# A change to a kernel

A Trainium2 kernel in raw Bass. Each change is traced through the code before it is run; then its result is given, and at the end why.

## The inputs

From the reference program:

~~~python
D_MODEL = 1024
BATCH = 1
SEQ = 256
DEPTH = 2
CTX_LEN = 256
GRID_W = 64
N_DIR = 2
N_BRANCH = 3
BRANCH_WIDTH = 512
RMS_EPS = 1e-6
NEG_INF = -1e30
RWKV_HEAD = 64
RWKV_HEADS = BRANCH_WIDTH // RWKV_HEAD
RWKV_DECAY_LORA = 64
RWKV_A_LORA = 64
RWKV_V_LORA = 32
RWKV_G_LORA = 128
RWKV_LNX_EPS = 64e-5
NA_HEAD = 64
NA_HEADS = BRANCH_WIDTH // NA_HEAD
NA_WIN_R = 8
NA_WIN_C = 16
NA_QC = 16
NA_BAND = NA_QC + NA_WIN_C
NA_NCB = GRID_W // NA_QC
MLSTM_HEADS = 4
MLSTM_DQK = 64
MLSTM_DV = BRANCH_WIDTH // MLSTM_HEADS
MLSTM_CHUNK = 64
GATE_CAP = 15.0
ROPE_ROT = MLSTM_DQK // 4
ROPE_BASE = 10000.0
N_EXPERTS = 64
TOP_K = 8
N_GROUPS = 8
TOPK_GROUPS = 4
D_EXPERT = 128
D_SHARED = 256
ROUTED_SCALE = 2.5
RWKV_COLS = 3 * BRANCH_WIDTH + N_DIR * RWKV_DECAY_LORA + N_DIR * RWKV_A_LORA + RWKV_G_LORA
NA_COLS = 3 * BRANCH_WIDTH
MLSTM_QK = MLSTM_HEADS * MLSTM_DQK
MLSTM_COLS = 2 * MLSTM_QK + 2 * BRANCH_WIDTH + 2 * N_DIR * MLSTM_HEADS
GATE_COLS = N_BRANCH * D_MODEL
~~~

The reference program's inputs, by name, type and shape:

~~~text
x: float32 [1, 256, 1024]
c: float32 [1, 1024]
ctx: float32 [1, 256, 1024]
c_ctx: float32 [1024]
w_ada: float32 [2, 1024, 6144]
b_ada: float32 [2, 6144]
norm1_g: float32 [2, 1024]
norm2_g: float32 [2, 1024]
w_in: float32 [2, 1024, 8080]
rw_mu: float32 [2, 1920]
rw_w0: float32 [2, 2, 512]
rw_w2: float32 [2, 2, 64, 512]
rw_a0: float32 [2, 2, 512]
rw_a2: float32 [2, 2, 64, 512]
rw_k_k: float32 [2, 512]
rw_k_a: float32 [2, 512]
rw_r_k: float32 [2, 8, 64]
rw_g2: float32 [2, 128, 512]
rw_lnx_g: float32 [2, 512]
rw_lnx_b: float32 [2, 512]
rw_v0: float32 [1, 512]
rw_v1: float32 [1, 512, 32]
rw_v2: float32 [1, 32, 512]
na_qn_g: float32 [2, 64]
na_kn_g: float32 [2, 64]
na_rpb: float32 [2, 8, 15, 31]
ml_i_bias: float32 [2, 2, 4]
ml_f_bias: float32 [2, 2, 4]
ml_norm_g: float32 [2, 512]
w_branch: float32 [2, 3, 512, 1024]
w_out: float32 [2, 1024, 1024]
moe_router: float32 [2, 1024, 64]
moe_bias: float32 [2, 64]
moe_w_gate: float32 [2, 64, 1024, 128]
moe_w_up: float32 [2, 64, 1024, 128]
moe_w_down: float32 [2, 64, 128, 1024]
sh_w_gate: float32 [2, 1024, 256]
sh_w_up: float32 [2, 1024, 256]
sh_w_down: float32 [2, 256, 1024]
~~~

## The kernel

This version passes the check below. Parts that the changes do not touch are left out, as marked.

~~~python
from contextlib import ExitStack
import numpy as np
import concourse.bass as bass
from concourse import mybir
F32 = mybir.dt.float32
U32 = mybir.dt.uint32
ALU = mybir.AluOpType
ACT = mybir.ActivationFunctionType
AX = mybir.AxisListType
P = 128
D = 1024
KD = D // P
SEQ = 256
CTX = 256
T = CTX + SEQ
DEPTH = 2
C = 512
KC = C // P
GRID_W = 64
HD = 64
HEADS = C // HD
L = 64
# ... lines 23 to 26 left out
E_ROUTED = 64
# ... lines 28 to 45 left out
R_T, K_T, V_T, WD_T, AD_T, GD_T, GATE_T = 0, 4, 8, 12, 13, 14, 15
NQ_T, NK_T, MQ_T, MK_T, MO_T = 0, 4, 8, 10, 12
PAR = {}
def _par_layout():
    at = 0
# ... lines 51 to 59 left out
    at = 0
# ... lines 61 to 69 left out
def constants():
    c = np.zeros((P, NCST), np.float32)
    def put(name, a):
        at, n = CST[name]
# ... lines 74 to 82 left out
    inv = (np.float32(10000.0) ** (-np.arange(16, dtype=np.float32) / np.float32(16))).astype(np.float32)
# ... lines 84 to 117 left out
    def __init__(self, sem, base=0):
        self.sem = sem
        self.base = base
    def at(self, n):
        return self.base + n
# ... lines 123 to 142 left out
    def cst(self, name, rows=P):
        at, n = CST[name]
        return self.cst_sb[0:rows, at:at + n]
    def par(self, l, name, rows=P):
        at, n = PAR[name]
# ... lines 148 to 153 left out
    at, g = {2: (1, "n1"), 3: (1, "n1"), 8: (4, "n2"), 9: (4, "n2")}[b]
    for s in range(2):
        last = dve.scalar_tensor_tensor(
            out=k.mod[:, l, s, b * 4:(b + 1) * 4], in0=k.mod[:, l, s, b * 4:(b + 1) * 4], scalar=1.0,
            in1=k.par(l, g)[:, b * 4 - at * KD:(b + 1) * 4 - at * KD], op0=ALU.add, op1=ALU.mult)
# ... lines 159 to 176 left out
        last = pe.matmul(out, k.gate_ring[:, v % k.slots, c], h[:, c], start=c == 0, stop=c == KD - 1)
    if c1 == KD:
        last.then_inc(k.ahead_done.sem, 1)
def gate_out(act, k, v, src):
    act.wait_ge(k.ahead_done.sem, k.ahead_done.at(v + 1))
    act.activation(k.gates[:, v], src, ACT.Copy).then_inc(k.ahead_out.sem, 1)
# ... lines 183 to 190 left out
def stage_start(nc, k, x, h, pr):
# ... lines 192 to 197 left out
    with ExitStack() as ctx:
        tmp = ctx.enter_context(nc.sbuf_tensor("start_tmp", [P, KD, T], F32))
# ... lines 200 to 205 left out
        ps = ctx.enter_context(nc.psum_tensor("mod_ps", [P, 2, 512], F32))
# ... lines 207 to 209 left out
        with nc.Block(no_gpsimd_drain=True) as block:
# ... lines 211 to 222 left out
            def _(act):
# ... lines 224 to 230 left out
                for j in range(ADA_FIRST):
                    act.wait_ge(block_done.sem, block_done.at(j + 1))
                    if j >= 2:
                        act.wait_ge(turned.sem, turned.at(j - 1))
                    act.activation(row[:, j % 2], ps[:, j % 2, 0:P], ACT.Copy).then_inc(row_out.sem, 1)
# ... lines 236 to 241 left out
            def _(pe):
# ... lines 243 to 249 left out
                def turn(j):
                    pe.wait_ge(row_out.sem, row_out.at(j + 1))
                    pe.transpose(psT[:, j, 0:P], row[:, j % 2], k.cst("ident")).then_inc(turned.sem, 1)
# ... lines 253 to 263 left out
            def _(dve):
# ... lines 265 to 272 left out
                for b in range(ADA_FIRST):
                    dve.wait_ge(turned.sem, turned.at(b + 1))
# ... lines 275 to 307 left out
def stage_norm(nc, k, l, x, h, t0, rt, xg, more_xg, sw):
# ... lines 309 to 314 left out
    M = len(segments) * E_ROUTED
    psScore, psBias = rt.bank[:, 1, 0:N], rt.bank[:, 0, 0:1]
    BY_DVE = 2
    with ExitStack() as ctx:
        tmp = ctx.enter_context(nc.sbuf_tensor(f"norm_tmp{l}", [P, KD, T], F32))
# ... lines 320 to 322 left out
        ps = ctx.enter_context(nc.psum_tensor(f"norm_ps{l}", [P, 512], F32))
        def parts(c):
            for s in range(2):
                if s * CTX >= t0:
                    cols = slice(s * CTX, (s + 1) * CTX)
                    yield (h[:, c, cols], tmp[:, c, cols], k.mod[:, l, s, 4 * KD + c:4 * KD + c + 1],
                           k.mod[:, l, s, 3 * KD + c:3 * KD + c + 1])
        with nc.Block(no_gpsimd_drain=True) as block:
            @block.sync
            def _(sp):
# ... lines 333 to 336 left out
                sp.dma_start(xg[:, 1:], xg[:, 0:1].broadcast_to([P, ROWS_AHEAD[l] - 3, D])).then_inc(k.cleared.sem, 16)
                sp.dma_start(more_xg, xg[:, 0:1].broadcast_to([P, 2, D])).then_inc(k.cleared.sem, 16)
# ... lines 339 to 364 left out
            def _(dve):
# ... lines 366 to 393 left out
                for j, half in enumerate(halves):
                    cols = slice(j * CTX, (j + 1) * CTX)
# ... lines 396 to 435 left out
def stage_projection(nc, k, l, h, pr, pn, vna, vml):
# ... lines 437 to 460 left out
        before = units[:len(pair_of)]
# ... lines 462 to 473 left out
    with ExitStack() as ctx:
        def sb(name, shape):
            return ctx.enter_context(nc.sbuf_tensor(f"win_{name}{l}", shape, F32))
        ps = ctx.enter_context(nc.psum_tensor(f"win_ps{l}", [P, NB, 512], F32))
        if NA:
            psA = ctx.enter_context(nc.psum_tensor(f"win_psA{l}", [P, 512], F32))
# ... lines 480 to 516 left out
        with nc.Block(no_gpsimd_drain=True) as block:
            @block.sync
            def _(sp):
                def load_ada(a):
                    if a >= 2:
                        sp.wait_ge(ada_summed.sem, ada_summed.at(a - 1))
                    src = k.d_ada[ada[a][0], ada[a][1]].rearrange("p (k n) -> p k n", k=KD)
                    for i in range(2):
                        sp.dma_start(halves[a % 2][i], src[:, i * HK:(i + 1) * HK]).then_inc(ada_in[a % 2].sem, 16)
# ... lines 526 to 589 left out
            def _(act):
                def row_out(a):
# ... lines 592 to 594 left out
                    act.activation(row[:, a % 2], psA[:, 0:P], ACT.Copy).then_inc(ada_out.sem, 1)
                for u, (pair, j, m) in enumerate(units):
                    q, n = first_done[u], 4 * j + m
                    act.wait_ge(done.sem, done.at(q + 1))
                    if pair:
                        if pair_of[u] >= 2:
                            act.wait_ge(taken.sem, taken.at(pair_of[u] - 1))
                        act.activation(p1[:, pair_of[u] % 2], ps[:, q % NB, 0:256], ACT.Copy).then_inc(act_out.sem, 1)
# ... lines 603 to 609 left out
            def _(dve):
# ... lines 611 to 659 left out
                if NA:
# ... lines 661 to 663 left out
                    dve.memset(psA[:], 0.0).then_inc(zeroed.sem, 1)
                else:
                    token_sums()
                for u, (pair, j, m) in enumerate(units):
                    p, q, n = pair_of[u], first_done[u], 4 * j + m
                    if pair:
                        own, one = tmp[:, p % 2], p1[:, p % 2]
# ... lines 671 to 681 left out
                        dve.tensor_tensor(own[:, 0], product("p6"), one, ALU.add).then_inc(dve_out.sem, 1)
                        dve.drain()
                        dve.memset(k.scratch[:, 0:1], 0.0).then_inc(taken.sem, 1)
                        dve.tensor_tensor(own[:, 1], product("p7"), own[:, 0], ALU.add).then_inc(dve_out.sem, 1)
# ... lines 686 to 715 left out
def stage_attention(nc, k, l, pn, vna, h1):
# ... lines 717 to 719 left out
    NU = len(units)
# ... lines 721 to 731 left out
    with ExitStack() as ctx:
# ... lines 733 to 756 left out
        with nc.Block(no_gpsimd_drain=True) as block:
# ... lines 758 to 772 left out
            def _(act):
                for i in range(NP):
                    act.activation(ksq[:, i], pn[:, NK_T + i], ACT.Square).then_inc(sq_done.sem, 1)
# ... lines 776 to 793 left out
                def turned_out(v):
                    for e in range(2):
# ... lines 796 to 799 left out
                        act.activation(pt[:, e, 0:n], psT[:, e, 0:n], ACT.Copy).then_inc(pt_out.sem, 1)
# ... lines 801 to 942 left out
def stage_mlstm(nc, k, l, pr, pn, vml, h1):
# ... lines 944 to 954 left out
    with ExitStack() as ctx:
# ... lines 956 to 981 left out
        psA = pp("psA", [P, 3, 512])
# ... lines 983 to 999 left out
        def sources(j, d):
            own = range(2) if j < 2 else range(2, 4)
            return [i for i in range(2) if j >= 2] + [i for i in own if (i <= j if d == 0 else i >= j)]
        with nc.Block(no_gpsimd_drain=True) as block:
# ... lines 1004 to 1022 left out
            def _(act):
# ... lines 1024 to 1047 left out
                for u, (h, d) in enumerate(units):
                    row = d * 4 + h
                    def diagonal(i):
                        act.wait_ge(arg_done.sem, arg_done.at(u + 1))
                        n, cols = w_at(i, i)
                        return act.activation(w[:, d, n, cols], arg[:, d, i * P:(i + 1) * P], ACT.Exp,
                                              bias=gT[:, i, row:row + 1])
                    def full(i, j):
                        n, cols = w_at(i, j)
# ... lines 1057 to 1061 left out
                    act.activation(bs[:, d, c0:T], psB[:, c0:T], ACT.Copy).then_inc(bs_done.sem, 1)
# ... lines 1063 to 1086 left out
            def _(dve):
# ... lines 1088 to 1114 left out
                def argue(u):
                    h, d = units[u]
                    dve.wait_ge(bs_done.sem, bs_done.at(u + 1))
                    dve.tensor_tensor(arg[:, d, c0:T].rearrange("p (j n) -> p j n", n=P),
                                      bs[:, d, c0:T].rearrange("p (j n) -> p j n", n=P),
                                      tri[:, d].unsqueeze(1).broadcast_to([P, NQ, P]), ALU.add).then_inc(arg_done.sem, 1)
# ... lines 1121 to 1173 left out
            def _(pe):
# ... lines 1175 to 1187 left out
                for i in range(6):
                    src = g[:, i * P:(i + 1) * P] if i < 4 else gc[:, (i - 4) * P:(i - 3) * P]
                    last = pe.transpose(psN[:, 0, i * 8:(i + 1) * 8], src, k.cst("ident", 8)[:, 0:8])
# ... lines 1191 to 1198 left out
                def scores(h):
# ... lines 1200 to 1203 left out
                    for i in range(2):
                        pe.matmul(psA[:, i, c0:T], pn[r:r + HD, kt, i * P:(i + 1) * P], pn[r:r + HD, qt, c0:T],
                                  start=True, stop=True)
                    for i in range(2):
                        last = pe.matmul(psA[:, 2, i * SEQ:(i + 1) * SEQ],
                                         pn[r:r + HD, kt, CTX + i * P:CTX + (i + 1) * P], pn[r:r + HD, qt, CTX:T],
                                         start=True, stop=True)
                    last.then_inc(qk_done.sem, 1)
                def mix(u):
# ... lines 1213 to 1215 left out
                    for j in TILES:
                        pe.wait_ge(pw_done.sem, pw_done.at(NG * u + (2 if j < 2 else NG)))
                        own = sources(j, d)
                        for i in own:
                            n, cols = w_at(i, j)
                            last = pe.matmul(num[:, j // 2, j % 2], pw[:, d, n, cols], vml[:, i, h],
                                             start=i == own[0], stop=i == own[-1])
# ... lines 1223 to 1247 left out
def stage_rwkv_features(nc, k, l, pr, pn, sg, aa, kk, ka, g, h):
# ... lines 1249 to 1272 left out
    with ExitStack() as ctx:
        def sb(name, shape):
            return ctx.enter_context(nc.sbuf_tensor(f"rf_{name}{l}", shape, F32))
# ... lines 1276 to 1279 left out
        reset = pn[:, NK_T + 2:NK_T + 4].rearrange("p a t -> p (a t)")[:, 0:T // L * (L + 1)].rearrange(
# ... lines 1281 to 1288 left out
        ps = ctx.enter_context(nc.psum_tensor(f"rf_ps{l}", [P, 4, 512], F32))
# ... lines 1290 to 1298 left out
        with nc.Block(no_gpsimd_drain=True) as block:
# ... lines 1300 to 1320 left out
            def _(act):
                def own(i):
# ... lines 1323 to 1326 left out
                def job(n):
# ... lines 1328 to 1333 left out
                    elif kind == "a":
                        last = act.activation(aa[:, d, c], ps[:, n % 4], ACT.Sigmoid,
                                              bias=k.par(l, "a0")[:, d * KC + c:d * KC + c + 1])
                    elif kind == "v1":
                        last = act.activation(low[:], ps[0:32, n % 4], ACT.Copy)
# ... lines 1339 to 1342 left out
                for i in range(4):
                    own(i)
# ... lines 1345 to 1347 left out
                for i in range(4, FIRST):
                    own(i)
                at = FIRST
                for n in range(G):
                    if n % 2 and at < NT:
                        own(at)
# ... lines 1354 to 1458 left out
            def _(pe):
# ... lines 1460 to 1473 left out
                for n, (kind, d, c) in enumerate(jobs):
# ... lines 1475 to 1481 left out
                    elif n >= 4 and d == 0:
                        pe.wait_ge(lora_out.sem, lora_out.at(n - 2))
                    o = ps[:, n % 4]
                    if kind in "wa":
                        src, wt = (pr[:, WD_T], w2) if kind == "w" else (pr[:, AD_T], a2)
                        r = d * HD
                        last = pe.matmul(o, wt[r:r + HD, c * P:(c + 1) * P], src[r:r + HD], start=True, stop=True)
                    elif kind == "g":
                        last = pe.matmul(o[:, first(GD_T):T], g2[:, c * P:(c + 1) * P], pr[:, GD_T, first(GD_T):T],
                                         start=True, stop=True)
                    elif kind == "v1":
# ... lines 1493 to 1496 left out
                        if c == 0:
                            pe.wait_ge(lora_out.sem, lora_out.at(n))
                        last = pe.matmul(o, v2[:, c * P:(c + 1) * P], low[:], start=True, stop=True)
                    last.then_inc(lora_done.sem, 1)
                    fill(BEFORE * KD + sum(map(pieces, range(n))), pieces(n))
        for x, n in zip((w_in, mix_done, sum_done, own_done, shifted, act_done, lora_done, lora_out, vf_moved, kk_raw,
                         ksq_done, ksum_done, kclamped, klogged, kroot_done, kk_done, ka_done, saved),
                        (16, 1, NT, NT, NT, 2, len(jobs), G, 16, KC, KC, KC, KC, KC, KC, KC, KC, 32)):
# ... lines 1505 to 1514 stand in the diff
    NST = T // L
    NV = T // P
    late = l == DEPTH - 1
    outs = range(NCH if late else 0, NST)
    with ExitStack() as ctx:
        def sb(name, shape):
            return [ctx.enter_context(nc.sbuf_tensor(f"sc_{name}{l}{d}", shape, F32)) for d in range(2)]
        bb = sb("bb", [P, KC, L])
        kd = sb("kd", [P, KC, L])
        S2 = sb("S2", [P, KC, L])
        rise = sb("rise", [P, KC, L])
        fall = [sb(f"fall{b}", [P, KC, L + 1]) for b in range(3)]
        ra = [sb("ra", [P, KC, 2, L]),
              [pn[:, NK_T + d].rearrange("p (c a n) -> p c a n", c=KC, a=2) for d in range(2)]]
        hat = [sb(f"hat{b}", [P, KC, 2, L]) for b in range(2)]
        room = h[:].rearrange("p c t -> p (c t)").rearrange("p (b d o c n) -> p b d o c n", b=2, d=2, o=2, c=KC)
# ... lines 1531 to 1536 stand in the diff
        rhs = sb("rhsb", [P, KC, L])
        S = sb("S", [P, KC, L])
        ps = [ctx.enter_context(nc.psum_tensor(f"sc_ps{l}{d}", [P, 4, 512], F32)) for d in range(2)]
        def half(d, bank, i):
            return ps[d][:, bank, i * 256:(i + 1) * 256].rearrange("p (c n) -> p c n", c=KC)
        psA = [ps[d][:, 0:2].rearrange("p b (h n) -> p b h n", n=P) for d in range(2)]
        psW = [half(d, 0, 0) for d in range(2)]
        psWT = [half(d, 1, 0) for d in range(2)]
        psA2 = [[half(d, 2, 1)[o * HD:(o + 1) * HD] for o in range(2)] for d in range(2)]
# ... lines 1546 to 1548 left out
        psR = [half(d, 3, 0) for d in range(2)]
# ... lines 1550 to 1552 left out
        def chunk(d, n):
            seg, i = n // NCH, n % NCH
            return seg * NCH + (i if d == 0 else NCH - 1 - i)
        def columns(d, n):
            return slice(chunk(d, n) * L, (chunk(d, n) + 1) * L)
        def w(eng, d, name, n, count=1):
            s = sem[d][name]
            eng.wait_ge(s.sem, s.at(count + (n - (outs.start if name == "rows" else 0)) * per_step[name]))
        def y_read(n):
            return 1 + len(range(outs.start, max(n, outs.start)))
        eye = k.cst("eye").unsqueeze(1).broadcast_to([P, KC, L])
        with nc.Block(no_gpsimd_drain=True) as block:
            @block.scalar
            def _(act):
                def exponentials(d, n):
                    if n:
                        w(act, d, "feats", n - 1)
                        w(act, d, "queries", n - 1)
                    sums = sg[:, d, :, chunk(d, n)]
                    act.activation(rise[d][:], sums[:, :, 1 - d:1 - d + L], ACT.Exp, scale=DECAY)
                    act.activation(fall[n % 3][d][:], sums, ACT.Exp, scale=-DECAY).then_inc(sem[d]["exps"].sem, 1)
                def values(j):
                    act.wait_ge(values_ps.sem, values_ps.at(j + 1))
                    src = psV[j % 2]
                    for i, r in ((0, 0), (1, HD)):
                        at = uv[:, 2 * j + i]
                        last = act.activation(at[HD:P].rearrange("p h n -> p (h n)"), src[r:r + HD], ACT.Copy)
                    last.then_inc(values_out.sem, 1)
                def copied(d, n, m):
                    w(act, d, "nn", n, m + 1)
                    act.activation(NT[d][:], psWT[d], ACT.Copy).then_inc(sem[d]["wtout"].sem, 1)
                def token_major(d, n):
                    w(act, d, "turned", n)
                    act.activation(bk[d][:].rearrange("p h n -> p (h n)"), psBK[d], ACT.Copy).then_inc(sem[d]["tok"].sem, 1)
# ... lines 1587 to 1596 stand in the diff
                                right_side(d, n)
                            if m == 4:
                                token_major(d, n)
                    if n + 2 < NST:
                        exponentials(0, n + 2)
                    for d in range(2):
                        at = uv[:, chunk(d, n)]
# ... lines 1604 to 1609 stand in the diff
                        if n in outs:
                            w(act, d, "rows", n)
                            act.activation(y[:, d, :, chunk(d, n), 0:L], psY[d], ACT.Copy
                                           ).then_inc(sem[d]["yout"].sem, 1)
                        if n + 1 < NST:
                            copied(d, n + 1, 0)
                for d in range(2):
# ... lines 1617 to 1622 stand in the diff
                    step(n)
                act.wait_ge(bonus_done.sem, bonus_done.at(1))
            def operands(eng, d, n):
                col = columns(d, n)
                w(eng, d, "exps", n)
                eng.tensor_tensor(bb[d][:], kk[:, :, col], aa[:, d, :, col], ALU.mult)
                eng.tensor_tensor(kd[d][:], ka[:, :, col], aa[:, d, :, col], ALU.mult)
                eng.drain()
                eng.tensor_tensor(kd[d][:], kd[d][:], pr[:, K_T:K_T + KC, col], ALU.add)
                eng.drain()
                if n > 1:
                    w(eng, d, "turned", n - 2)
                eng.tensor_tensor(hat[n % 2][d][:, :, 0], bb[d][:], rise[d][:], ALU.mult)
                eng.tensor_tensor(hat[n % 2][d][:, :, 1], kd[d][:], rise[d][:], ALU.mult
                                  ).then_inc(sem[d]["feats"].sem, 1)
            @block.gpsimd
            def _(pool):
                for b in range(2):
# ... lines 1641 to 1651 stand in the diff
                    f = j // NCH * NCH + max(j % NCH, NCH - 1 - j % NCH)
                    for d in range(2):
                        w(pool, d, "queries", f)
                    col = slice(j * L, (j + 1) * L)
                    both, key = aa[:, 0, :, col], pr[:, K_T:K_T + KC, col]
                    pool.tensor_tensor(both, both, aa[:, 1, :, col], ALU.add)
                    pool.drain()
                    pool.tensor_tensor(both, both, ka[:, :, col], ALU.mult)
# ... lines 1660 to 1664 left out
                    pool.tensor_tensor(both, both, k.par(l, "rk").unsqueeze(2).broadcast_to([P, KC, L]), ALU.mult)
# ... lines 1666 to 1668 left out
                for n in range(1, NST):
# ... lines 1670 to 1677 left out
            def _(dve):
                for d in range(2):
                    dve.memset(S[d][:], 0.0).then_inc(sem[d]["state"].sem, 1)
                    dve.memset(k.scratch[:, d:d + 1], 0.0).then_inc(sem[d]["yout"].sem, 1)
                dve.drain()
                def level_mask(d, m):
                    lev = k.cst(f"lev{d}").rearrange("p (m n) -> p m n", m=6)[:, m]
                    return lev.unsqueeze(1).broadcast_to([P, KC, L])
                def rows_query(d, n):
                    w(dve, d, "exps", n)
                    dve.tensor_tensor(ra[n % 2][d][:, :, 0], pr[:, R_T:R_T + KC, columns(d, n)], fall[n % 3][d][:, :, 1 - d:1 - d + L],
                                      ALU.mult)
                def key_query(d, n):
                    dve.scalar_tensor_tensor(out=ra[n % 2][d][:, :, 1], in0=kk[:, :, columns(d, n)], scalar=-1.0,
                                             in1=fall[n % 3][d][:, :, d:d + L], op0=ALU.mult, op1=ALU.mult
                                             ).then_inc(sem[d]["queries"].sem, 1)
                def first_factor(d, n):
                    w(dve, d, "mats", n)
                    for o in range(2):
                        last = dve.copy_predicated(X0[d][:, o:HEADS:2], level_mask(d, 0)[o * HD:(o + 1) * HD].bitcast(U32), psA2[d][o])
                    last.then_inc(sem[d]["xi"].sem, 1)
                def factor(d, n, m):
                    w(dve, d, "nn", n, m)
                    dve.tensor_tensor(XI[d][:], psW[d], level_mask(d, m), ALU.mult).then_inc(sem[d]["xi"].sem, 1)
                def inverse(d, n):
                    w(dve, d, "nn", n, 6)
                    dve.tensor_tensor(NT[d][:].rearrange("p (b c) n -> p b c n", b=2), psI[d],
                                      eye.rearrange("p (b c) n -> p b c n", b=2), ALU.add).then_inc(sem[d]["inv"].sem, 1)
                def masks(d, n):
# ... lines 1707 to 1715 stand in the diff
                    dve.tensor_tensor(S2[d][:], S[d][:], psS[d], ALU.add)
                def decay(d, n):
                    if n in outs:
                        w(dve, d, "rows", n)
                    dve.tensor_tensor(S[d][:], S2[d][:], fall[n % 3][d][:, :, L - d * L].unsqueeze(2).broadcast_to([P, KC, L]),
                                      ALU.mult).then_inc(sem[d]["state"].sem, 1)
                def step(n):
                    for m in range(1, 5):
                        for d in range(2):
                            factor(d, n, m + 1)
                        if n + 1 < NST:
# ... lines 1727 to 1729 left out
                    if n + 1 < NST:
# ... lines 1731 to 1734 left out
                    if n + 1 < NST:
# ... lines 1736 to 1746 left out
                dve.wait_ge(filled.sem, filled.at(1))
# ... lines 1748 to 1752 left out
                for n in range(NST):
                    step(n)
            @block.tensor
            def _(pe):
                heads = [(h, h // 2, (h % 2) * HD) for h in range(HEADS)]
                def values(j):
                    if j >= 2:
                        pe.wait_ge(values_out.sem, values_out.at(j - 1))
# ... lines 1761 to 1763 left out
                def matrices(d, n):
                    w(pe, d, "queries", n)
                    w(pe, d, "feats", n)
                    if n:
                        w(pe, d, "inv", n - 1)
                        w(pe, d, "rout", n - 1)
                    for h, hp, r in heads:
                        pe.matmul(psA[d][:, h % 2, hp], hat[n % 2][d][r:r + HD, hp].rearrange("p a n -> p (a n)"),
                                  ra[n % 2][d][r:r + HD, hp].rearrange("p a n -> p (a n)"), start=True, stop=True)
                    if n:
                        w(pe, d, "tok", n - 1)
                    for h, hp, r in heads:
                        last = pe.matmul(psA2[d][h % 2][:, hp], ra[n % 2][d][r:r + HD, hp, 1], hat[n % 2][d][r:r + HD, hp, 0],
                                         start=True, stop=True)
                    last.then_inc(sem[d]["mats"].sem, 1)
                def level(d, n, m):
                    w(pe, d, "xi", n, m + 1)
                    if m:
                        w(pe, d, "wtout", n, m)
                    else:
                        w(pe, d, "masked", n)
                    def place(hp, r, m):
# ... lines 1786 to 1792 stand in the diff
                        for r in (0, HD):
                            to, wt, x = operands_of(hp, r)
                            pe.matmul(psW[d][to:to + HD, hp], wt, x, start=True, stop=True)
                    def backward(hp, out):
                        for r in (0, HD):
                            to, wt, x = operands_of(hp, r)
                            last = pe.matmul(out[to:to + HD], x, wt, start=True, stop=True)
                        return last
                    if m < 5:
# ... lines 1802 to 1804 left out
                        if m:
                            last.then_inc(sem[d]["across"].sem, 1)
                        between(d, n, m)
                        if m:
                            w(pe, d, "across", n, m)
                        for hp in range(KC // 2):
                            forward(hp + KC // 2)
                            last = backward(hp, psWT[d][:, hp])
                    else:
                        for hp in range(KC // 2):
                            for b in range(2):
                                last = backward(hp + b * KC // 2, psI[d][:, b, hp])
                    last.then_inc(sem[d]["nn"].sem, 1)
                def between(d, n, m):
# ... lines 1819 to 1834 stand in the diff
                            last = pe.transpose(psBK[d][:, hp * P:(hp + 1) * P],
                                                hat[n % 2][d][:, hp].rearrange("p a n -> p (a n)"), k.cst("ident"))
                        last.then_inc(sem[d]["turned"].sem, 1)
                def corrections(d, n):
                    w(pe, d, "rout", n)
                    w(pe, d, "inv", n)
                    for h, hp, r in heads:
                        last = pe.matmul(psU[d][r:r + HD, hp], NT[d][r:r + HD, hp], rhs[d][r:r + HD, hp],
                                         start=True, stop=True)
                    last.then_inc(sem[d]["u"].sem, 1)
                def state_product(d, n):
                    w(pe, d, "uout", n)
                    if n + 1 == NST:
                        return
                    w(pe, d, "xi", n + 1)
                    for h, hp, r in heads:
                        last = pe.matmul(psS[d][r:r + HD, hp], bk[d][:, h], uv[:, chunk(d, n), h], start=True, stop=True)
                    last.then_inc(sem[d]["s"].sem, 1)
                def rows_of_chunk(d, n):
                    if n in outs:
                        for h, hp, r in heads:
                            pe.matmul(psY[d][r:r + HD, hp], uv[:, chunk(d, n), h], M[n % 2][d][:, h % 2, hp, 0:L],
                                      start=hp == 0, stop=False)
                def rows_of_state(d, n):
                    if n in outs:
                        for h, hp, r in heads:
                            last = pe.matmul(psY[d][r:r + HD, hp], S[d][r:r + HD, hp], ra[n % 2][d][r:r + HD, hp, 0],
                                             start=False, stop=hp == KC - 1)
                        last.then_inc(sem[d]["rows"].sem, 1)
                def step(n):
# ... lines 1865 to 1867 left out
                    if n + 1 < NST:
# ... lines 1869 to 1875 left out
                    for d in range(2):
                        if n + 1 < NST:
# ... lines 1878 to 1880 left out
                for j in range(NV):
                    values(j)
                pe.wait_ge(values_out.sem, values_out.at(NV))
# ... lines 1884 to 1887 left out
                for n in range(NST):
                    step(n)
        for d in range(2):
            for n in names:
                if n == "yout":
                    sem[d][n].advance(y_read(NST))
                elif n == "rows":
                    sem[d][n].advance(len(outs))
                elif n == "s":
                    sem[d][n].advance(NST - 1)
                else:
                    sem[d][n].advance(per_step[n] * NST)
        bonus_done.advance(1)
        values_ps.advance(NV)
        values_out.advance(NV)
        filled.advance(2)
def stage_rwkv_readout(nc, k, l, pr, bonus, g, y, h, late_gates):
# ... lines 1905 to 1909 left out
    def rows(d, c):
# ... lines 1911 to 1913 left out
    with ExitStack() as ctx:
# ... lines 1915 to 1920 left out
        psV = ctx.enter_context(nc.psum_tensor(f"ro_psV{l}", [P, KC, 512], F32))
        psB = ctx.enter_context(nc.psum_tensor(f"ro_psB{l}", [P, 2, 512], F32))
        with nc.Block(no_gpsimd_drain=True) as block:
# ... lines 1924 to 1929 left out
            def _(dve):
                for c in range(KC):
                    dve.tensor_tensor(rows(0, c), rows(0, c), rows(1, c), ALU.add).then_inc(y_sum.sem, 1)
                for c in range(KC):
                    dve.wait_ge(mean_ps.sem, mean_ps.at(c + 1))
                    dve.scalar_tensor_tensor(out=rows(0, c), in0=blocks(psM[:, c % 2, 0:N]), scalar=-1.0 / HD,
                                             in1=rows(0, c), op0=ALU.mult, op1=ALU.add).then_inc(cen.sem, 1)
# ... lines 1937 to 1939 left out
                for c in range(KC):
                    dve.wait_ge(root_done.sem, root_done.at(c + 1))
                    dve.tensor_tensor(rows(0, c), rows(0, c), blocks(root[:, c]), ALU.mult).then_inc(scaled.sem, 1)
                for c in range(KC):
                    dve.wait_ge(affine.sem, affine.at(c + 1))
                    dve.drain()
                    dve.tensor_tensor(rows(0, c), rows(0, c), blocks(t1[:, c]), ALU.add)
                    dve.drain()
                    dve.tensor_tensor(blocks(pr[:, R_T + c, t0:T]), rows(0, c), blocks(g[:, c, t0:T]), ALU.mult
                                      ).then_inc(out_done.sem, 1)
            @block.scalar
            def _(act):
                for c in range(KC):
                    act.wait_ge(cen.sem, cen.at(c + 1))
                    act.activation(blocks(sq[:, c]), rows(0, c), ACT.Square).then_inc(sq_done.sem, 1)
# ... lines 1955 to 1961 left out
                for c in range(KC):
                    act.wait_ge(scaled.sem, scaled.at(c + 1))
                    act.activation(rows(0, c), rows(0, c), ACT.Identity, scale=k.par(l, "lg")[:, c:c + 1],
# ... lines 1965 to 1968 left out
            def _(pe):
# ... lines 1970 to 1976 left out
                for c in range(KC):
# ... lines 1978 to 1980 left out
                    pe.matmul(blocks(psM[:, c % 2, 0:N]), k.cst("blk"), rows(0, c), start=True, stop=True
# ... lines 1982 to 1995 left out
def merge_plan(blocks, m0):
# ... lines 1997 to 2011 left out
    last = (now + 3.0, ("end", 0, 0))
    on_pe = {at: [] for _, at in hooks + [last]}
    turned = []
    def announce(a, when):
        free = [x for x in hooks if x[0] >= when and (not turned or x[0] > turned[-1][0])] + [last]
# ... lines 2017 to 2020 left out
        turned.append(second)
    sections, now, i, ready, finished = [], 0.0, 0, {}, 0
    for v in range(2 * KD):
        m = v if v < KD else None
        room = ends[v + 1] - (1.5 if v < KD else 0.0) if v + 1 < 2 * KD else 1e6
        now = max(now, ends[v]) + (OWN if v < KD else 0.8)
        items = []
        while i < blocks * KD and now + PIECE <= room:
            needed = i % KD == KD - 1 and finished < i // KD
            if needed and turned[finished][0] + 0.5 > room:
                break
            if finished < len(turned) and (needed or turned[finished][0] + 0.5 <= now):
                now = max(now, turned[finished][0] + 0.5)
# ... lines 2034 to 2044 left out
def stage_merge(nc, k, l, pr, pn, x, h, late_gates, t0, x_source):
# ... lines 2046 to 2064 left out
    with ExitStack() as ctx:
# ... lines 2066 to 2082 left out
        branch = (lambda c: pr[:, R_T + c, t0:T], lambda c: pn[:, NQ_T + c, t0:T], lambda c: pn[:, MO_T + c, t0:T])
        with nc.Block(no_gpsimd_drain=True) as block:
# ... lines 2085 to 2109 left out
            def _(pool):
                for i in range(2 * NA):
# ... lines 2112 to 2114 left out
                    half = slice(i % 2 * HK, (i % 2 + 1) * HK)
# ... lines 2116 to 2183 left out
            def _(act):
                def rows_out(at):
                    for kind, a in on_pe[at]:
                        if kind == "modulate":
# ... lines 2188 to 2190 left out
                            act.activation(row[:, a % 2], mod_banks(a)[0][:, 0:P], ACT.Copy).then_inc(ada_out.sem, 1)
# ... lines 2192 to 2292 left out
def stage_moe(nc, k, l, x, t0, gj, ring, h, rt, xg, more_y):
# ... lines 2294 to 2296 left out
    NH, NP, NU, UNITS = expert_units(l)
# ... lines 2298 to 2308 left out
    (table, ht_late, rows_clear, waited, turned, xt_out, xg_done, xs_done, xa_done, flipped, flip_out, y_done, out0, out1, next_list,
     next_ps, next_out) = k.signals("xp_table", "ht_late", "xp_clear", "xp_waited", "xp_turned", "xp_xt", "xp_gu", "xp_sig", "xp_act", "xp_flip",
                          "xp_flip_out", "xp_y", "xp_out0", "xp_out1", "xp_next", "xp_next_ps", "xp_next_out", fresh=True)
    with ExitStack() as ctx:
        def sb(name, shape, dt=F32):
# ... lines 2314 to 2321 left out
        tok = sb("tok", [P, NU], U32)
# ... lines 2323 to 2391 left out
        with nc.Block(no_gpsimd_drain=True) as block:
# ... lines 2393 to 2419 left out
            def _(pool):
                pool.memset(k.scratch[:, 0:1], 0.0).then_inc(y_done.sem, NU)
                pool.memset(k.scratch[:, 1:2], 0.0).then_inc(turned.sem, AHEAD)
# ... lines 2423 to 2435 left out
                def gather(r, u):
                    pool.wait_ge(turned.sem, rows_free(r, u))
# ... lines 2438 to 2466 left out
            def _(pe):
# ... lines 2468 to 2539 left out
                with pe.Fori(0, R) as r:
                    def turn(u):
# ... lines 2542 to 2546 left out
                        last.then_inc(turned.sem, 1)
# ... lines 2548 to 2595 left out
            def _(act):
# ... lines 2597 to 2600 left out
                for tt in range(NTT):
                    for q in range(2):
# ... lines 2603 to 2605 left out
                        act.activation(ht[:, tt % 2, q * 4:q * 4 + 4], psH[:, q], ACT.Copy).then_inc(ht_out.sem, 1)
# ... lines 2607 to 2611 left out
                with act.Fori(0, R) as r:
                    def tokens_out(u):
                        act.wait_ge(turned.sem, n_at(r, u) + AHEAD + 1)
# ... lines 2615 to 2623 left out
                    def rows_out(u):
                        act.wait_ge(y_done.sem, n_at(r, u) + NU + 1)
                        act.wait_ge(stored[u % OUT].sem, out_free(r, u))
                        act.activation(y_rows[u % OUT][:, 0:512], psY[:, 0], ACT.Copy).then_inc(out0.sem, 1)
# ... lines 2628 to 2637 left out
            def _(dve):
# ... lines 2639 to 2712 left out
                dve.tensor_scalar(far[:], pos[:], float(NH), k.cst("upper")[:, 0:1], ALU.is_ge, ALU.mult)
                dve.tensor_scalar(inc[:], pos[:], float(NH), float(HALF), ALU.is_lt, ALU.mult)
                dve.drain()
                dve.tensor_scalar(lo[:], far[:], FAR, k.cst("upper")[:, 1:2], ALU.mult, ALU.add)
# ... lines 2717 to 2744 left out
                dve.tensor_scalar(tok[:], dst[:], 3, None, ALU.logical_shift_right).then_inc(table.sem, 1)
# ... lines 2746 to 2781 left out
                with dve.Fori(0, R) as r:
# ... lines 2783 to 2822 left out
                    dve.tensor_scalar(tok[:], nxt[:], 3, None, ALU.logical_shift_right).then_inc(table.sem, 1)
# ... lines 2824 to 2828 left out
def stage_combine(nc, k, l, x, t0, gj, h=None, pr=None):
    N = T - t0
    NTT = N // P
    SL, PER = 8, 2
# ... lines 2833 to 2838 left out
    diag_done, summed, mixed, turned, x_done, out_done = k.signals(
# ... lines 2840 to 2845 left out
    with ExitStack() as ctx:
        own = SL // 2 if norm else SL
        yg_own = ctx.enter_context(nc.sbuf_tensor(f"cb_yg{l}", [P, own, PER, D], F32))
        yg = [yg_own[:, j] for j in range(own)]
        if norm:
# ... lines 2851 to 2853 left out
            tmp = ctx.enter_context(nc.sbuf_tensor(f"cn_tmp{l}", [P, 2, KD, P], F32))
# ... lines 2855 to 2858 left out
        ps = ctx.enter_context(nc.psum_tensor(f"cb_ps{l}", [P, 2, KD, P], F32))
        d_y = k.d_y.rearrange("(t p g j) n -> t g p j n", p=P, g=NG, j=PER)
        with nc.Block(no_gpsimd_drain=True) as block:
# ... lines 2862 to 2912 left out
            def _(dve):
# ... lines 2914 to 2929 left out
                def residual(tt):
                    dve.wait_ge(turned.sem, turned.at(tt + 1))
                    s = (t0 + tt * P) // CTX
                    cols = slice(t0 + tt * P, t0 + (tt + 1) * P)
# ... lines 2934 to 2943 left out
                for tt in range(NTT):
                    for i, j in enumerate(BY_DVE):
# ... lines 2946 to 2949 left out
                        if i == 0:
                            if tt >= 2:
                                dve.wait_ge(turned.sem, turned.at(tt - 1))
# ... lines 2953 to 2972 left out
            def _(pe):
# ... lines 2974 to 2980 left out
                for tt in range(NTT):
# ... lines 2982 to 2995 left out
                    last.then_inc(turned.sem, 1)
# ... lines 2997 to 3008 left out
def hybrid_backbone_kernel(nc, d):
# ... lines 3010 to 3019 left out
    with ExitStack() as top:
        def keep(name, shape, dt=F32):
# ... lines 3022 to 3031 left out
        pn = keep("pn", [P, 16, T])
        x = pn[:, NK_T:NK_T + KD]
        gj = [keep(f"gj{l}", [P, (T if l < DEPTH - 1 else CTX) // P * TOP_K]) for l in range(DEPTH)]
        for l in range(DEPTH):
            t0 = 0 if l < DEPTH - 1 else CTX
            with ExitStack() as lay:
                pr = lay.enter_context(nc.sbuf_tensor(f"pr{l}", [P, 16, T], F32))
# ... lines 3039 to 3092 left out
    def wt(w, cols=None):
# ... lines 3094 to 3165 left out
~~~

## The check

Each version is built for the chip and then run in the instruction-level simulator with its race detector on. The run must end, and the outputs must be finite and agree with the reference within bounds. A version can fail by a data race, a semaphore race, a deadlock, NaN or inf, wrong values, a read of memory that it has not written, or a refusal by the build. The simulator fills memory that was never written with NaN and refuses most reads of bytes that still belong to an earlier tile. The race detector takes semaphore waits and drains, with what follows from them, as order. Queue order serves between TensorE's matmuls and transposes, except in the row-tile case below; on another engine it does not order a compute instruction's write after an earlier compute instruction's read, whatever the distance. It also counts as data races, when nothing orders them, two engines on one PSUM bank and 32-partition quadrant, reads included; two matmuls from different row tiles of one tiling mode into one bank and quadrant; and two Pool instructions in which different Q7 cores both read or both write the same 16 partitions, the cores being counted from each operand's start partition. A wait on an engine's compute instruction covers its earlier compute instructions. Most reads of SBUF or PSUM bytes last written under another tensor's name are refused, padding included.

## Change 1, to the kernel above

~~~diff
--- before.py
+++ after.py
@@ -1505,10 +1505,10 @@
             x.advance(n)
         end_ahead(k, NF)
 def stage_rwkv_scan(nc, k, l, pr, pn, sg, aa, kk, ka, y, h):
-    names = ("exps", "feats", "queries", "mats", "turned", "masked", "tok", "xi", "across", "nn", "wtout", "inv", "r",
+    names = ("exps", "feats", "queries", "mats", "turned", "masked", "tok", "xi", "across", "nn", "wtout", "inv", "keys", "olds", "r",
              "rout", "u", "uout", "s", "rows", "yout", "state")
     per_step = dict(exps=1, feats=1, queries=1, mats=1, turned=1, masked=1, tok=1, xi=6, across=4, nn=6, wtout=5, inv=1,
-                    r=1, rout=1, u=1, uout=1, s=1, rows=1, yout=1, state=1)
+                    keys=1, olds=1, r=1, rout=1, u=1, uout=1, s=1, rows=1, yout=1, state=1)
     sem = [dict(zip(names, k.signals(*[f"scan{d}_{n}" for n in names]))) for d in range(2)]
     bonus_done, values_ps, values_out, filled = k.signals("scan_bonus", "scan_values_ps", "scan_values_out", "scan_filled")
     NCH = SEQ // L
@@ -1531,6 +1531,7 @@
         M = [[room[:, b, d] for d in range(2)] for b in range(2)]
         NT = sb("NT", [P, KC, L])
         XI = sb("XI", [P, KC, L])
+        own = [pn[0:HD, NK_T + 4 + d].rearrange("p (h n) -> p h n", h=HEADS) for d in range(2)]
         X0 = [pn[0:HD, NK_T + 2 + d].rearrange("p (h n) -> p h n", h=HEADS) for d in range(2)]
         bk = sb("bk", [P, HEADS, L])
         uv = ctx.enter_context(nc.sbuf_tensor(f"sc_uv{l}", [P, NST, HEADS, L], F32))
@@ -1587,10 +1588,26 @@
                 def right_side(d, n):
                     w(act, d, "r", n)
                     act.activation(rhs[d][:], psR[d], ACT.Copy, scale=0.5).then_inc(sem[d]["rout"].sem, 1)
+                def query_keys(d, n):
+                    w(act, d, "queries", n)
+                    if n < 2:
+                        act.wait_ge(filled.sem, filled.at(n + 1))
+                    act.activation(M[n % 2][d][0:HD, 0, :, L:P], ra[n % 2][d][0:HD, :, 1], ACT.Copy)
+                    act.activation(M[n % 2][d][0:HD, 1, :, L:P], ra[n % 2][d][HD:P, :, 1], ACT.Copy).then_inc(sem[d]["keys"].sem, 1)
+                def old_state(d, n):
+                    for e in range(2):
+                        w(act, e, "state", n)
+                    at = uv[:, chunk(d, n)]
+                    act.activation(at[0:HD, 0:HEADS:2], S[d][0:HD], ACT.Copy)
+                    act.activation(at[0:HD, 1:HEADS:2], S[d][HD:P], ACT.Copy).then_inc(sem[d]["olds"].sem, 1)
                 def step(n):
                     for m in range(1, 5):
                         for d in range(2):
                             copied(d, n, m)
+                            if m == 1:
+                                old_state(d, n)
+                            if n + 1 < NST and m == 4 and d == 0:
+                                query_keys(0, n + 1)
                             if n == 0 and m == 1:
                                 exponentials(d, 1)
                             if m == 2:
@@ -1604,6 +1621,8 @@
                         w(act, d, "u", n)
                         act.activation(at[0:HD, 0:HEADS:2], psU[d][0:HD], ACT.Copy)
                         act.activation(at[0:HD, 1:HEADS:2], psU[d][HD:P], ACT.Copy).then_inc(sem[d]["uout"].sem, 1)
+                    if n + 1 < NST:
+                        query_keys(1, n + 1)
                     if n + 2 < NST:
                         exponentials(1, n + 2)
                     for d in range(2):
@@ -1617,6 +1636,8 @@
                     exponentials(d, 0)
                 for j in range(NV):
                     values(j)
+                for d in range(2):
+                    query_keys(d, 0)
                 for d in range(2):
                     copied(d, 0, 0)
                 for n in range(NST):
@@ -1641,11 +1662,8 @@
                     pool.memset(room[:, b], 0.0)
                     if b == 0:
                         for d in range(2):
-                            pool.tensor_copy(X0[d], k.cst("eye", HD).unsqueeze(1).broadcast_to([HD, HEADS, L]))
-                    pool.drain()
-                    for o in range(2):
-                        for d in range(2):
-                            pool.tensor_copy(room[0:HD, b, d, o, :, L:P], eye[0:HD])
+                            for to in (X0[d], own[d]):
+                                pool.tensor_copy(to, k.cst("eye", HD).unsqueeze(1).broadcast_to([HD, HEADS, L]))
                     pool.drain()
                     pool.memset(k.scratch[:, 2 + b:3 + b], 0.0).then_inc(filled.sem, 1)
                 def bonus(j):
@@ -1707,9 +1725,16 @@
                     if n < 2:
                         dve.wait_ge(filled.sem, filled.at(n + 1))
                     w(dve, d, "mats", n)
-                    kept = k.cst(f"mra{d}").unsqueeze(1).broadcast_to([P, KC, P]).bitcast(U32)
-                    for o in range(2):
-                        last = dve.copy_predicated(M[n % 2][d][:, o], kept, psA[d][:, o])
+                    kept = k.cst(f"mra{d}")
+                    src = psA[d].rearrange("p b h n -> p (b h) n")
+                    to = M[n % 2][d].rearrange("p o c n -> p (o c) n")
+                    def mask(rows, cols):
+                        part = kept[rows, cols]
+                        return part.unsqueeze(1).broadcast_to([part.shape[0], HEADS, L]).bitcast(U32)
+                    lower, upper, every = slice(0, HD), slice(HD, P), slice(0, P)
+                    dve.copy_predicated(own[d], mask(lower, slice(L, P)), src[lower, :, L:P])
+                    dve.copy_predicated(to[upper, :, L:P], mask(upper, slice(L, P)), src[upper, :, L:P])
+                    last = dve.copy_predicated(to[every, :, 0:L], mask(every, slice(0, L)), src[every, :, 0:L])
                     last.then_inc(sem[d]["masked"].sem, 1)
                 def add_products(d, n):
                     w(dve, d, "s", n)
@@ -1786,7 +1811,7 @@
                         return HD - r if hp >= KC // 2 and m % 2 else r
                     def operands_of(hp, r):
                         if m == 0:
-                            return place(hp, r, 1), M[n % 2][d][0:HD, r // HD, hp, L:P], X0[d][:, 2 * hp + r // HD]
+                            return place(hp, r, 1), own[d][:, r // HD * KC + hp], X0[d][:, 2 * hp + r // HD]
                         at = place(hp, r, m)
                         return place(hp, r, m + 1), NT[d][at:at + HD, hp], XI[d][at:at + HD, hp]
                     def forward(hp):
@@ -1819,16 +1844,15 @@
                     if m == 0:
                         if n:
                             rows_of_state(d, n - 1)
-                    elif m == 1:
-                        w(pe, d, "state", n)
+                    elif m == 2:
+                        if n == 0:
+                            pe.wait_ge(values_out.sem, values_out.at(NV))
+                        w(pe, d, "olds", n)
+                        w(pe, d, "keys", n)
                         pe.wait_ge(sem[d]["yout"].sem, sem[d]["yout"].at(y_read(n)))
                         for h, hp, r in heads:
-                            pe.matmul(psR[d][r:r + HD, hp], ra[n % 2][d][r:r + HD, hp, 1], S[d][r:r + HD, hp],
-                                      start=hp == 0, stop=False)
-                    elif m == 2:
-                        for h, hp, r in heads:
-                            last = pe.matmul(psR[d][r:r + HD, hp], M[n % 2][d][HD:P, h % 2, hp, L:P],
-                                             uv[HD:P, chunk(d, n), h], start=False, stop=hp == KC - 1)
+                            last = pe.matmul(psR[d][r:r + HD, hp], M[n % 2][d][:, h % 2, hp, L:P], uv[:, chunk(d, n), h],
+                                             start=True, stop=True)
                         last.then_inc(sem[d]["r"].sem, 1)
                     elif m == 3:
                         for hp in range(KC):
~~~

### Trace

1. Hunks in order.
- Names and `per_step`: semaphores "keys" and "olds" per direction, one count a step.
- `own[d]`: `pn[0:HD, 8+d]` viewed as [64, 8, 64], beside `X0` at tiles 6 and 7.
- Act: `query_keys(d,n)` writes `M[n%2][d][0:HD, o, :, L:P]` from `ra[..., 1]`. `old_state(d,n)` writes `uv[0:HD, chunk(d,n)]` from `S[d]`.
- Act step: `old_state` after `copied(d,n,1)`, `query_keys(0,n+1)` after `copied(0,n,4)`, `query_keys(1,n+1)` after the `uout` loop, and `query_keys(d,0)` in the prologue.
- Pool: the eye copies into `M` go, and `own[d]` is filled with eye instead.
- DVE `masks`: three `copy_predicated` calls, to `own`, to upper M columns L:P, and to M columns 0:L.
- PE level 0: `own[d][:, r//HD*KC + hp]` replaces M's lower block.
- PE `between`: the m==1 work and its waits go. At m==2 one K=128 matmul per head goes into `psR`.

2. Algebra of `psR`. Before: `ra[r:r+HD,hp,1]`^T S plus `M[HD:P,...,L:P]`^T `uv[HD:P]`. Now the lower 64 rows of M hold `ra[0:HD,:,1]` for o=0 and `ra[HD:P,:,1]` for o=1, and the lower rows of `uv` hold S for even heads at `0:HEADS:2` and odd heads at `1:HEADS:2`. For h=3: hp=1, r=64, M slot o=1, c=1, uv head 3, which is `S[HD:P, 1]`. The sum over 128 rows is the same pair of products. `start=True` per head clears only bits of the bank and quadrants. Data of earlier hp stay, and none of these groups accumulates further.

3. Does that clearing hurt another open group in bank 3? The placement of `psY` is left out. Suppose it shares the bank. `rows_of_state(d,n-1)` runs in `between` at m==0, closing the group before m==2. `rows_of_chunk(d,n)` reads the new u, which needs `rout(n)`, so it opens later. The old code also used a start at hp==0 in this bank in each quadrant. Closed.

4. Shapes and indices of `masks`. `psA[d]` is [P,2,4,128] over banks 0 and 1; strides 512 and 128 merge into 8 heads of 128. M is [P,2,4,128] out of `room` (4096 / 32 = 128), which also merges. Mask parts are [64,64], [64,64], [128,64], each broadcast to 8 heads of 64. The own index is b*4+hp, and level 0 reads `r//HD*KC + hp`, the same. Each copy has data and destination at one start partition, and the mask too (0, 64, 0). Data are in PSUM, so there is no pair of SBUF tensor inputs in different quadrants beyond mask and destination, which agree. One read over two PSUM banks is allowed on this chip by the Trainium skill's Advanced Engine Details.

5. Background of `own`. Pool writes eye at b==0, drains, then raises `filled` to 1. `masks(d,0)` waits `filled.at(1)`. Kept positions are rewritten every step and others stay eye, as in the former lower block. The buffer is single. Is level 0 of n-1 finished reading when `masks(d,n)` writes? `masks` waits `mats(n)`; `matrices(d,n)` waits `inv(n-1)`, whose DVE instruction waited `nn` 6 of n-1, after level 0. Closed. PE sees `own` through `masked`, raised by the last of the three DVE copies.

6. Do tiles 8 and 9 of `pn` hold anything live? They are `MQ_T`, the mLSTM queries, and part of x's view. The printed merge branches read `pn` at `NQ_T + c` and `MO_T + c`, tiles 0–3 and 12–15. The scan already overwrites x's tiles 4 to 7, so x is not held there. The calls in the top function, and where `kk`, `ka` and `y` live, are left out. Printed lines show no reader of 8 and 9 later in the scan. This stays a residual risk.

7. M lower columns L:P. Pool memsets `room[:, b]` and raises `filled` to b+1. `query_keys` waits `filled.at(n+1)` for n<2, so the zeroing is ordered. For n=2, slot 0 was last read there by R(0), and Act waited `r(0)` in `right_side(d,0)`. DVE writes upper L:P and all of 0:L, disjoint bytes. `rows_of_chunk` reads only 0:L. Closed.

8. `ra` gains Act as reader. `key_query(d,n+2)` rewrites the same slot on DVE. PE waits `keys(n)` at m==2 of n, before `nn` 3 of n; DVE's `factor(d,n,3)` waits that `nn`, before step n+1, where n+2 belongs. `rows_query` writes slot index 0, which Act does not read.

9. `S` gains Act as reader. `old_state(d,n)` must precede `decay(d,n)`. `add_products` waits `s(n)`, after PE waited `uout(n)`, which Act raised after `olds(n)`. Then `decay` follows. RAW: `state` starts at 1 by the memset; `w(act,e,"state",n)` waits n+1, i.e. `decay(e,n-1)`. Closed.

10. `uv` has no direction index. With NCH=4, n=1 gives chunks 1 and 2, n=2 gives chunks 2 and 1. Can `old_state(0,2)` overwrite chunk 2 while direction 1 still uses u(1,1)? It waits `state(1,2)` at 3. That is `decay(1,1)`, which waited `rows(1,1)` when 1 is in `outs` and came after `s(1,1)`. When 1 is not in `outs`, `rows_of_chunk` does not read. At one n the chunks i and 3-i never meet. The loop over both e closes it. n=5 to 6 in the second segment repeats this.

11. `uout` overwrites the old state. PE waits `rout(n)` before `corrections`, Act's `right_side` waited `r(n)`, so R(n) has read. Upper rows of `uv` come from `values`, waited by `values_out.at(NV)`. No unwritten byte is read at n=0: S is zeroed and `state` waited.

12. Removed m==1 waits. `state(d,n)` and `yout` stood before the R matmuls. `olds(d,n)` implies `state` for both directions, and `yout` is waited at m==2, still before the first `psR` write. Between them PE writes in `ps[d]` only `psW` and `psWT` (banks 0 and 1), banks that level 0 wrote already without the m==1 waits. `psR` of n-1 was read before `rout(n-1)`, waited in `corrections`. No row-tile mix: all eight matmuls use the full 128 rows.

13. Deadlock by `olds`? Act at step n, m==1, d==0 has `nn` 2 of direction 0 and waits `state(1,n)`. DVE runs `factor(0,n,2)` and `factor(1,n,2)` adjacently in its loop. Formerly `nn` 2 of direction 1 needed `state(1,n)`, so `decay(1,n-1)` had to come before `factor(1,n,2)` and hence before that pair. It needs `rows(1,n-1)` from PE at level 0 of direction 1, which needs no `copied(.,n,1)`. No cycle.

14. Deadlock by `keys`? At m==4, d==0, Act waits `queries(0,n+1)`. DVE can pass `factor(1,n,5)`, which needs level 4 and hence `copied(1,n,3)`, already done. The exact place of `key_query(0,n+1)` is left out; only behind `inverse(1,n)` would it close a cycle. `exponentials(0,n+2)`, shortly after, waits the same count. `query_keys(1,n+1)` precedes `exponentials(1,n+2)`, which waits it anyway. In the prologue `queries(d,0)` needs only `exps`, raised before.

15. Counts. keys: one at 0 plus NST-1, total 8. olds: 8. `advance(per_step*NST)` gives 8 for both. Four more semaphores are taken; the pool is left out.

16. Weighing. No printed line leads to a failure. The riskiest new access is `old_state` writing the shared `uv` chunk of the other direction, closed by the `state` wait on both e. What remains is unseen: tiles 8 and 9, the place of `key_query`, the semaphore total. The forecast is a pass.

Verdict before the run: it passes the check (chance of passing: 80 in 100).

### Result

The version passed the check. It also gave the right result on a Trainium2 chip.

## Why change 1 passed

A near version failed with a data race:

~~~text
RaceCondition: Single-core race (core 0)
WRITE(h1_0) without proper synchronization with prior op WRITE(h1_0) which is Pool instruction #17, but this WRITE is only synchronized with Pool instructions through #16.
Prior Instruction I-4618 :  PL Memset out=[dt.float32@h1_0_set:[[4096, 128], [1, 2048]]] mode=Const constant=0 
Current Instruction I-4144 : ACT Activation wait:S[ml_root_85]>=2 out=[dt.float32@h1_0_set+64:[[4096, 64], [128, 4], [1, 64]]] in=[dt.float32@sc_ra00_set+64:[[512, 64], [128, 4], [1, 64]], 0, 1, 0] func=ActivationFunctionType.Copy 
~~~

From that version to this one:

~~~diff
--- before.py
+++ after.py
@@ -1591,4 +1591,6 @@
                 def query_keys(d, n):
                     w(act, d, "queries", n)
+                    if n < 2:
+                        act.wait_ge(filled.sem, filled.at(n + 1))
                     act.activation(M[n % 2][d][0:HD, 0, :, L:P], ra[n % 2][d][0:HD, :, 1], ACT.Copy)
                     act.activation(M[n % 2][d][0:HD, 1, :, L:P], ra[n % 2][d][HD:P, :, 1], ACT.Copy).then_inc(sem[d]["keys"].sem, 1)
~~~

`query_keys(d, 0)` is the place most likely to break. Change 1 makes Act a writer of `M[n % 2][d][0:HD, o, :, L:P]`, bytes inside `room[:, b]`, which Pool clears with `pool.memset(room[:, b], 0.0)`. Its wait on `queries` follows `exps` and DVE work, and none of the printed waits on that path reaches Pool. The line that orders the two writes is `act.wait_ge(filled.sem, filled.at(n + 1))`. Pool raises `filled` after the memset and a drain, once per buffer, so n = 0 and n = 1 need it. From n = 2 on, Act has already waited.

The near version lacks exactly that wait. Its message names both writers of `h1_0`: the Pool memset I-4618, 2048 elements from offset 0, and Act's I-4144, which writes `h1_0_set+64` from `sc_ra00`. That is the first copy of `query_keys(0, 0)` in layer 0, the one for the even heads (o = 0). Act was synchronized with Pool only through #16, and the memset is #17. The rule, two writes of the same bytes from different engines need proper synchronization, is what the message applies, and the Trainium skill's big-picture page calls unsynced access to the same memory a hazard. On a chip a late memset could zero the queries; that was not run.

The other new reuse, old state in the shared `uv`, holds by `w(act, e, "state", n)` for both e.

The trace in hindsight. The forecast was right. Step 7 decided it: it names the `filled` wait before Act's write and the memset it orders, though step 16 ranks `old_state` as riskier. Steps 9, 10 and 12 close the `S`, `uv` and `psR` risks. The counts recompute: `state` at 3 for n = 2 in step 10, and 8 `keys` and 8 `olds` per direction in step 15. Steps 3, 6, 14 and 15 rested on left-out lines: where `psY` lies, who reads tiles 8 and 9, the place of `key_query`, the semaphore pool. The pass settles the deadlock, space and semaphore doubts for this build, and shows no wrong value from tiles 8 and 9.

To carry over. When a write into a buffer moves to another engine, check that the new writer itself waits for the engine that clears that buffer, for each of its double-buffered halves on first use.
